# A change to a kernel

A Trainium2 kernel in raw Bass. Each change is traced through the code before it is run; then its result is given, and at the end why.

## The inputs

From the reference program:

~~~python
D_MODEL = 1024
BATCH = 1
SEQ = 1024
DEPTH = 1
CHUNK = 64
Q_BLOCK = 128
HEAD_DIM = 64
N_HEADS_A = 8
N_HEADS_B = 8
IDX_HEADS = 8
IDX_DIM = 64
TOPK_MAX = 256
ROPE_DIM = HEAD_DIM // 4
ROPE_THETA = 500000.0
N_GROUPS = 4
EXPERTS_PER_GROUP = 8
N_EXPERTS = N_GROUPS * EXPERTS_PER_GROUP
TOPK_IN_GROUP = 2
D_EXPERT = 512
EXPERT_BLOCK = 128
RMS_EPS = 1e-6
NEG_INF = -1e30
ATTN_SCALE = HEAD_DIM ** -0.5
IDX_SCALE = IDX_DIM ** -0.5
W_IN_SPLITS = (N_HEADS_A * HEAD_DIM, HEAD_DIM, HEAD_DIM, IDX_HEADS * IDX_DIM, IDX_DIM, IDX_HEADS,
               N_HEADS_B * HEAD_DIM, N_HEADS_B * HEAD_DIM, N_HEADS_B * HEAD_DIM, N_HEADS_B,
               D_MODEL, D_MODEL)
W_IN_COLS = sum(W_IN_SPLITS)
kernel_name = 'hybrid_dsa_fox_hiermoe_adaln_block'
_drawn_inputs = setup_inputs
def setup_inputs(seed: int = 0) -> dict:
    key = jax.random.key(seed)
    ks = jax.random.split(key, 24)
    L, D = DEPTH, D_MODEL
    def nrm(k, shape, scale):
        return jax.random.normal(k, shape, jnp.float32) * scale
    x = nrm(ks[0], (BATCH, SEQ, D), 1.0)
    c = nrm(ks[1], (BATCH, D), 1.0)
    start = jax.random.randint(ks[2], (BATCH, 1), 0, 64, dtype=jnp.int32) * CHUNK
    positions = (start + jnp.arange(SEQ, dtype=jnp.int32)[None, :]).astype(jnp.int32)
    return {
        'x': x,
        'c': c,
        'positions': positions,
        'w_mod': nrm(ks[3], (L, D, 6 * D), D ** -0.5),
        'b_mod': nrm(ks[4], (L, 6 * D), 0.02),
        'g_mix': 1.0 + nrm(ks[5], (L, D), 0.02),
        'w_in': nrm(ks[6], (L, D, W_IN_COLS), D ** -0.5),
        'b_forget': 2.0 + nrm(ks[7], (L, N_HEADS_B), 0.5),
        'w_out_a': nrm(ks[8], (L, N_HEADS_A * HEAD_DIM, D), (N_HEADS_A * HEAD_DIM) ** -0.5),
        'w_out_b': nrm(ks[9], (L, N_HEADS_B * HEAD_DIM, D), (N_HEADS_B * HEAD_DIM) ** -0.5),
        'w_out': nrm(ks[10], (L, D, D), D ** -0.5),
        'g_ffn': 1.0 + nrm(ks[11], (L, D), 0.02),
        'w_group': nrm(ks[12], (L, D, N_GROUPS), D ** -0.5),
        'b_group': nrm(ks[13], (L, N_GROUPS), 0.01),
        'w_router': nrm(ks[14], (L, D, N_EXPERTS), D ** -0.5),
        'b_router': nrm(ks[15], (L, N_EXPERTS), 0.01),
        'w_e_gate': nrm(ks[16], (L, N_EXPERTS, D, D_EXPERT), D ** -0.5),
        'w_e_up': nrm(ks[17], (L, N_EXPERTS, D, D_EXPERT), D ** -0.5),
        'w_e_down': nrm(ks[18], (L, N_EXPERTS, D_EXPERT, D), D_EXPERT ** -0.5),
        'g_final': 1.0 + nrm(ks[19], (D,), 0.02),
    }
def setup_inputs(seed=0):
    import zlib
    import numpy as np
    out = dict(_drawn_inputs(seed))
    spreads = {}
    factors = {'b_group': 6.754, 'b_router': 4.293, 'g_final': 2.839}
    for name, (base, spread) in spreads.items():
        noise = np.random.default_rng([zlib.crc32(name.encode()), seed]).standard_normal(out[name].shape)
        drawn = base * np.exp(spread * noise) if base else spread * noise
        out[name] = __import__('jax').numpy.asarray(drawn.astype(out[name].dtype))
    for name, factor in factors.items():
        out[name] = (out[name] * factor).astype(out[name].dtype)
    return out
~~~

## The kernel

This version passes the check below. Parts that the changes do not touch are left out, as marked.

~~~python
from contextlib import ExitStack
import numpy as np
import concourse.bass as bass
from concourse import mybir
# ... lines 5 to 10 stand in the diff
AX = mybir.AxisListType
ds = bass.ds
P = 128
D = 1024
S = 1024
KT = D // P
TT = S // P
HD = 64
# ... lines 19 to 25 left out
NG, EPG = 4, 8
NE = NG * EPG
FE = 512
NSEL = 2
NT = 2
TB = P // NT
DQ = D // NT
FQ = FE // NT
NX = DQ // P
NH_T = FQ // P
AHEAD = 2 * NT
SETS = 3
BLOCKS = (S * NSEL // TB + NE + AHEAD - 1) // AHEAD * AHEAD
RUN = S // TB
ROWS = BLOCKS + AHEAD
# ... lines 41 to 43 left out
U = 1024
# ... lines 45 to 52 left out
UNITS = [("b", p, b) for p in range(PAIRS) for b in range(TT - 1, -1, -1)]
UNITS += [("a", p, b) for p in range(PAIRS) for k in range(TT // 2) for b in (TT - 1 - k, k)]
N_B, N_U = PAIRS * TT, 2 * PAIRS * TT
TILES = [b for _, _, b in UNITS[N_B:N_B + TT]]
LEAD = 3
# ... lines 58 to 73 left out
class Tally:
    def __init__(self, sem):
        self.sem, self.n, self.i, self.per, self.n0 = sem, 0, None, 0, 0
    def up(self, ins, by=1):
        ins.then_inc(self.sem, by)
        self.n += by
        return self.now()
    def now(self):
        return self.n if self.i is None else self.i * self.per + self.n
# ... lines 83 to 88 left out
def build(nc, x, c, positions, w_mod, b_mod, g_mix, w_in, b_forget, w_out_a, w_out_b, w_out, g_ffn,
# ... lines 90 to 98 left out
    with ExitStack() as ctx:
# ... lines 100 to 103 left out
        ident = sb("ident", [P, P])
# ... lines 105 to 107 left out
        with nc.sbuf_tensor("arena", [P, 51 * U], F32) as arena:
            pass
        rounded = [sb(f"rounded{u}", [P, U], F32R) for u in range(51)]
        def at(u, n, shape=None):
            a = arena[:, int(u * U):int(u * U) + n]
            if shape is not None:
                names = " ".join(f"a{k}" for k in range(len(shape)))
                a = a.rearrange(f"p ({names}) -> p {names}", **{f"a{k}": s for k, s in enumerate(shape)})
            return a
        ps = ctx.enter_context(nc.psum_tensor("ps", [P, 8, 512], F32))
# ... lines 118 to 132 left out
        rstd = sm(TT)
# ... lines 134 to 192 left out
        gt1, sh2, a2, gt2 = acc[2:6]
# ... lines 194 to 196 left out
        mT = at(16, 8 * U, [KT, S])
# ... lines 198 to 202 left out
        x1 = at(0, 8 * U, [TT, D])
        ytmp = [at(42 + z, U) for z in range(2)]
        sqj = at(44, 512).bitcast(BF16)
        h2 = [at(49 + z, U) for z in range(2)]
        h2T = [at(24 + z, U, [KT, P]) for z in range(2)]
        wgr = at(44.5, KT * (NG + NE), [KT, NG + NE])
        bgr = ones[:, 0:NG + NE]
        lgt = small[:, late:late + TT * (NG + NE)].rearrange("p (t e) -> p t e", t=TT)
        doff = [26 * U]
        def dsp(n, shape=None):
            a = at(doff[0] / U, n, shape)
            doff[0] += n
            return a
        gmx, kmin, pgr, v1, v2, ee = (dsp(TT) for _ in range(6))
        g12 = dsp(2 * TT, [2, TT])
        key4, oh4, ex4 = (dsp(TT * NG, [TT, NG]) for _ in range(3))
        ein, key8 = (dsp(TT * EPG, [TT, EPG]) for _ in range(2))
# ... lines 220 to 227 stand in the diff
        i4, i8 = dsp(NG), dsp(EPG)
        ib, iq, part, trash = dsp(ROWS), dsp(P), dsp(1), dsp(1)
        dstf = dsp(2 * TT, [2, TT])
# ... lines 231 to 238 stand in the diff
        n_used = upper[:, 3 * NE:3 * NE + 1].bitcast(I32)
        w_gu = [at(u, 8 * U, [2, KT, FE]) for u in (8, 16, 0)]
        w_dn = [at(u, 4 * U, [FE // P, D]) for u in (34, 38, 28)]
# ... lines 242 to 272 left out
        h2_ok = sem("h2_ok")
        h2_out = [sem(f"h2_out{z}") for z in range(2)]
        h2t_ps = sem("h2t_ps")
        h2t_ok = sem("h2t_ok")
        r_in = sem("r_in")
        lg_ps = sem("lg_ps")
        lg_ok = sem("lg_ok")
# ... lines 280 to 285 left out
        m_ok = sem("m_ok")
        rank_ps = sem("rank_ps")
        hot_ok = sem("hot_ok")
        table_ps = sem("table_ps")
        table_ok = sem("table_ok")
        used_ok = sem("used_ok")
        wgu_in = [[sem(f"wgu_in{c}_{q}") for q in range(NT)] for c in range(SETS)]
# ... lines 293 to 343 left out
        dve_chain = sem("dve_chain")
# ... lines 345 to 386 left out
        def _(sp):
# ... lines 388 to 390 left out
            for n in range(4):
                sp.dma_start(mod1[n], w_mod_v[:, :, n * 512:(n + 1) * 512]).then_inc(mod_in[n], 16)
                if n == 1:
# ... lines 394 to 396 left out
                    sp.dma_start(bfb, b_forget[0:1, :].to_broadcast([P, NH])).then_inc(p_in, 16)
# ... lines 398 to 417 left out
            def bias_rows(p):
                for z in range(2):
                    sp.dma_start(bias[p % 2][z], cum_d[2 * p + z:2 * p + z + 1, :].to_broadcast([P, S])).then_inc(row_in[p % 2], 16)
# ... lines 421 to 437 left out
            for q in range(4):
                sp.dma_start(bmb[:, q, :], b_mod[0:1, (2 + q) * D:(3 + q) * D].to_broadcast([P, D])).then_inc(bmb_in, 16)
            sp.dma_start(gffn, g_ffn[0:1, :].to_broadcast([P, D])).then_inc(bmb_in, 16)
# ... lines 441 to 459 left out
            for t in range(TT):
                sp.dma_start(x1[:, t, :], x_v[t]).then_inc(x_in[t], 16)
            sp.dma_start(wgr[:, :, 0:NG], w_group[0].rearrange("(t q) n -> q t n", q=P), allow_slow_non_contiguous=True).then_inc(r_in, 16)
            sp.dma_start(wgr[:, :, NG:NG + NE], w_router[0].rearrange("(t q) n -> q t n", q=P), allow_slow_non_contiguous=True).then_inc(r_in, 16)
            sp.dma_start(bgr[:, 0:NG], b_group[0:1, :].to_broadcast([P, NG])).then_inc(r_in, 16)
            sp.dma_start(bgr[:, NG:NG + NE], b_router[0:1, :].to_broadcast([P, NE])).then_inc(r_in, 16)
            def weights_gu(c, e):
                for q in range(NT):
                    for j, w in enumerate((w_e_gate, w_e_up)):
                        sp.dma_start(w_gu[c][:, j, q * NX:(q + 1) * NX, :],
                                     w[0, ORDER[e]].rearrange("(q p t) n -> q p t n", q=NT, p=P)[q]).then_inc(wgu_in[c][q], 16)
            def weights_dn(c, e):
                sp.dma_start(w_dn[c].rearrange("p (q t) n -> p q t n", q=NT),
                             w_e_down[0, ORDER[e]:ORDER[e] + 1].rearrange("o (q p t) n -> p (o q) t n", q=NT, p=P)).then_inc(wdn_in[c], 16)
# ... lines 474 to 476 left out
            for t in range(TT):
                sp.wait_ge(x1_ok, 2 * t + 2)
# ... lines 479 to 485 stand in the diff
            sp.wait_ge(y_ps, 2 * TT)
            weights_gu(1, 1)
            weights_dn(1, 1)
# ... lines 489 to 495 stand in the diff
                free = sp.value_load(run_end[0:1, e - SETS:e - SETS + 1], min_val=1, max_val=BLOCKS)
                sp.wait_ge(gu_ps, free)
# ... lines 498 to 500 left out
            for e in range(SETS, NE):
                next_expert(e % SETS, e)
            sp.wait_ge(y_all, 1)
            for t in range(TT):
                sp.dma_start(x1[:, t, :], y_d[t * P:(t + 1) * P, :]).then_inc(x_in[t], 16)
            for t in range(TT):
                sp.wait_ge(f_ok, t + 1)
                sp.dma_start(out[0].rearrange("(t q) d -> t q d", q=P)[t], x1[:, t, :]).then_inc(out_ok, 16)
            sp.wait_ge(out_ok, 16 * TT)
        @block.gpsimd
        def _(pool):
            chain = Tally(pool_chain)
            def link(ins):
                pool.wait_ge(pool_chain, chain.up(ins))
            for j in range(HALF):
                pool.memset(invf[:, j:j + 1], float(np.float32(THETA) ** np.float32(-2 * j / ROPE))).then_inc(freq_ok, 1)
            for b in range(NSB):
                pool.memset(wm[:, b:b + 1], float(WB[B0 + b] - TOPK + 1)).then_inc(freq_ok, 1)
            pool.memset(ident[:], 0.0).then_inc(pool_chain, 1)
# ... lines 520 to 523 left out
            pool.affine_select(out=ident[:], in_=ident[:], compare_op=ALU.not_equal, fill=1.0, base=0,
                               pattern=[[-1, P]], channel_multiplier=1).then_inc(consts, 1)
            pool.affine_select(out=upper[:], in_=upper[:], compare_op=ALU.is_ge, fill=0.0, base=0,
                               pattern=[[1, P]], channel_multiplier=-1).then_inc(consts, 1)
            pool.wait_ge(p_in, 64)
            pool.wait_ge(consts, 3)
            for t in range(TT):
# ... lines 531 to 533 left out
                for j, col in enumerate((P_KI, P_KA)):
# ... lines 535 to 538 left out
                chain.up(pool.tensor_scalar(wi[:, t, :], kraw[t % 2][:, P_WI:P_WI + NH], float(np.float32(NH ** -0.5)), None, ALU.mult))
                pool.wait_ge(pool_chain, chain.now())
# ... lines 541 to 545 left out
            for n in range(N_B):
                _, p, b = UNITS[n]
# ... lines 548 to 551 left out
                for z in range(2):
                    diagonal = bias[p % 2][z][:, b * P:(b + 1) * P]
                    pool.affine_select(out=diagonal, in_=diagonal, compare_op=ALU.is_ge, fill=NEG, base=0,
                                       pattern=[[-1, P]], channel_multiplier=1).then_inc(mask_ok, 1)
            pool.wait_ge(yab_ps, 2 * KT)
            pool.wait_ge(x1_ok, 2 * TT)
# ... lines 558 to 569 stand in the diff
                pool.wait_ge(h2_out[z], 16 * TT // 2)
            def gather(b, q):
                pool.tensor_copy(idx_g[q], table[:, ds(b, 1), 0]).then_inc(idxg_ok, 1)
                pool.wait_ge(idxg_ok, b + 1)
                pool.sem_inc(stand, 1)
                pool.indirect_dma_start(xg[q], None, h2_q, bass.IndirectOffsetOnAxis(idx_g[q], 0)).then_inc(xg_in[q], 16)
            def scatter_rows(b, q):
                pool.tensor_copy(idx_s[q], table[:, ds(b, 1), 1:3].rearrange("p o f -> p (o f)")).then_inc(idxs_ok, 1)
# ... lines 578 to 583 stand in the diff
            used = pool.value_load(n_used[0:1, :], min_val=1, max_val=BLOCKS)
            pool.wait_ge(x1_out, 16 * (TT + 1))
            with pool.Fori(0, BLOCKS // AHEAD) as i:
                for q in range(AHEAD):
                    b, z = AHEAD * i + q, q % 2
                    with pool.If(b < used):
                        pool.wait_ge(xg_ok, b + 1)
                        pool.sem_inc(stand, 1)
                        gather(b + AHEAD, q)
                        pool.wait_ge(y_out[z], 8 * AHEAD * i + 16 * (q // 2))
                        pool.sem_inc(stand, 1)
# ... lines 595 to 598 left out
                        pool.sem_inc(stand, 1)
# ... lines 600 to 603 left out
            pool.sem_inc(y_all, 1)
        @block.scalar
        def _(act):
# ... lines 607 to 613 left out
            def turned_x(t):
                act.wait_ge(xt_ps, 2 * t + 1)
                act.activation(hT[:, 0:4, t * P:(t + 1) * P], ps[:, 2 * t % 6, :].rearrange("p (j m) -> p j m", j=4), ACT.Copy).then_inc(xt_act, 1)
            square(0)
            for t in range(TT):
# ... lines 619 to 621 left out
                act.activation(rstd[:, t:t + 1], ssq[:, t:t + 1], ACT.Sqrt).then_inc(sqrt_ok, 1)
# ... lines 623 to 625 left out
            for i, bank in enumerate((6, 4)):
                act.wait_ge(mrow_ps, i + 1)
                act.activation(mrow[i][0:1, :], ps[0:1, bank, :], ACT.Copy).then_inc(mrow_ok, 1)
# ... lines 629 to 636 left out
            def project_out(t):
# ... lines 638 to 642 left out
                act.activation(kraw[t % 2], ps[:, t % 2, 0:P_N], ACT.Copy).then_inc(q_copied, 1)
                act.activation(qtm[t % 2].rearrange("p h d -> p (h d)"), ps[:, 2 + t % 2, :], ACT.Copy).then_inc(q_copied, 1)
            def turned_out(t):
                act.wait_ge(it_ps, t + 1)
                act.activation(qiT[:, :, t * P:(t + 1) * P], ps[:, 4 + t % 2, :].rearrange("p (j m) -> p j m", j=4),
                               ACT.Copy).then_inc(it_copied, 1)
                act.activation(kT[:, :, t * P:(t + 1) * P], ps[:, 6 + t % 2, 0:2 * P].rearrange("p (j m) -> p j m", j=2),
                               ACT.Copy).then_inc(it_copied, 1)
# ... lines 651 to 659 left out
            for n in range(N_IU):
# ... lines 661 to 665 left out
                act.activation(relu[n % 2][:, 0:w], ps[:, b:b + 2, :].rearrange("p a b -> p (a b)")[:, 0:w], ACT.Relu,
                               scale=float(HD ** -0.5)).then_inc(relu_ok, 1)
            def pj_evac(p, g):
                act.wait_ge(pj_ps, 6 * p + g + 1)
                j, half = g // 2, g % 2
# ... lines 671 to 677 left out
                act.activation(dst, ps[:, 7, :], ACT.Copy, scale=float(HD ** -0.5) if j == 1 else 1.0).then_inc(pj_out, 1)
# ... lines 679 to 684 left out
            def scaled(n, z):
# ... lines 686 to 688 left out
                act.activation(buf, buf, ACT.Copy, scale=rinv[:, u:u + 1]).then_inc(n_done, 1)
            def turned(n, f):
# ... lines 691 to 694 left out
                act.activation(pT_of(n, g)[:, 0:2 * len(keys) * P], ps[:, 4 + k % 2, 0:2 * len(keys) * P], ACT.Copy).then_inc(pt_copied, 1)
            def qa_copy(i):
# ... lines 697 to 699 left out
                act.activation(atm[i % 2].rearrange("p h d -> p (h d)"), ps[:, 7, :], ACT.Copy).then_inc(qa_tm, 1)
            def qa_turned(i):
                k, t = qa_turn_at(i), TILES[i]
                act.wait_ge(t_done, k + 1)
                act.activation(qaT[:, :, t * P:(t + 1) * P], ps[:, 4 + k % 2, :].rearrange("p (j m) -> p j m", j=4), ACT.Copy).then_inc(pt_copied, 1)
            def high(kt):
# ... lines 706 to 709 left out
                act.activation(h_hi[kt], hT[:, kt, :], ACT.Copy).then_inc(hhi_ok, 1)
            for g in range(4):
                pj_evac(0, g)
            for n in range(-LEAD, N_U):
                if 1 <= n <= N_B:
                    _, p, b = UNITS[n - 1]
                    act.wait_ge(pv_done, GROUP_AT[n])
                    act.activation(oT[1][p][:, b * P:(b + 1) * P], ps[:, 6, 0:P], ACT.Copy).then_inc(o_done, 1)
# ... lines 718 to 737 left out
            def high_w(slot, n_in):
                act.wait_ge(wo_in[slot], n_in)
                for g in range(2):
                    act.activation(w_hi[slot][g], wO[slot][g].rearrange("q t n -> q (t n)"), ACT.Copy).then_inc(whi_ok, 1)
            act.wait_ge(t_done, TURN_AT[N_U])
            high_w(0, 64)
            high(KT - 1)
# ... lines 745 to 757 left out
            for t in range(TT + 1):
                if t < TT:
                    act.wait_ge(x1_ok, 2 * t + 2)
                    if t >= 1:
                        act.wait_ge(sq2_ok, t)
                    act.activation(sqj, x1[:, t, :], ACT.Square, accum_out=ssq[:, t:t + 1]).then_inc(sq2_ok, 1)
                    act.wait_ge(ms2_ok, t + 1)
# ... lines 765 to 774 stand in the diff
            act.activation(ee, ee, ACT.Exp).then_inc(d_e, 1)
            act.wait_ge(used_ok, 1)
            used = act.value_load(n_used[0:1, :], min_val=1, max_val=BLOCKS)
            def xt_copy(b):
                act.wait_ge(rows_ps, b + 1)
                act.activation(xT.rearrange("q a n -> q (a n)"), ps[:, 0, 0:DQ], ACT.Copy).then_inc(xt_c, 1)
# ... lines 781 to 783 left out
            def hid_turned(b):
                act.wait_ge(ht_ps, b + 1)
                act.activation(hidT.rearrange("q a n -> q (a n)"), ps[:, 4, 0:FQ], ACT.Copy).then_inc(ht_ok, 1)
            def row_copy(q, n):
                act.wait_ge(xg_in[q], n)
                act.activation(xrow, xg[q], ACT.Copy).then_inc(xg_ok, 1)
# ... lines 790 to 806 left out
            for t in range(TT):
# ... lines 808 to 810 left out
                act.activation(sqj, x1[:, t, :], ACT.Square, accum_out=ssq[:, t:t + 1]).then_inc(f_sq, 1)
                act.wait_ge(f_ms, t + 1)
                act.activation(rstd[:, t:t + 1], ssq[:, t:t + 1], ACT.Sqrt).then_inc(f_rt, 1)
        @block.tensor
        def _(pe):
# ... lines 816 to 877 left out
            for n in range(0, N_IU, 2):
# ... lines 879 to 882 left out
                for a in range(0, w, 512):
                    e = min(a + 512, w)
                    for z in range(2):
                        half = slice(z * HD, (z + 1) * HD)
# ... lines 887 to 890 left out
            def pj_group(p, g):
                j, half = g // 2, g % 2
# ... lines 893 to 906 left out
            def scores(n):
# ... lines 908 to 917 left out
                for a in range(0, WB[b], 512):
                    e = min(a + 512, WB[b])
                    for z in range(2):
                        half = slice(z * HD, (z + 1) * HD)
# ... lines 922 to 1006 left out
            with pe.Fori(0, KT // 2) as i:
                for z in range(4):
                    slot, half = z // 2, z % 2
                    w = wO[slot]
                    if half == 0:
                        pe.wait_ge(wo_in[slot], 64 * i + 64)
                    pe.wait_ge(mg_done, 4 * i + z + 1)
                    tok = slice(half * 512, (half + 1) * 512)
                    for g in range(2):
                        for kt in range(4):
                            m = pe.matmul(ps[:, 4 * half + 2 + g, :], w[2 + g][:, kt, :], oT[g][kt][:, tok], start=kt == 0, stop=kt == 3)
                    m.then_inc(yab_ps, 1)
                    if half == 0:
                        pe.wait_ge(wlo_ok, 4 * i + z + 2)
                    pe.wait_ge(hlo_ok, KT)
                    for g in range(2):
                        for kt in range(KT):
                            rows = slice(kt * P, (kt + 1) * P)
                            w_h, h_h = w_hi[slot][g][:, rows], h_hi[kt][:, tok]
                            for k, (a, b) in enumerate(((w_h, h_h), (w_h, h_lo[kt][:, tok]), (w_lo[slot][g][:, rows], h_h))):
# ... lines 1027 to 1032 stand in the diff
                        pe.wait_ge(mg_done, 2 * KT + 1 + t // 4)
                    for n in range(2):
                        if t >= 2:
                            pe.wait_ge(yt_ok, 2 * (t - 2) + n + 1)
                        for kt in range(KT):
                            if t == 0 and n == 0 and kt % 2 == 0:
# ... lines 1039 to 1072 stand in the diff
                pe.wait_ge(xg_ok, b + 1)
                rows_t = xrow.rearrange("r (p t) -> r t p", t=NX)
                for t in range(NX):
                    m = pe.transpose(ps[:, 0, t * P:(t + 1) * P], rows_t[:, t, :], ident[:])
                m.then_inc(rows_ps, 1)
            def gate_up(c, chunks):
                for k in chunks:
                    for o in range(NT):
                        m = pe.matmul(ps[o * TB:(o + 1) * TB, 2, 0:2 * FQ].rearrange("p (j n) -> p j n", j=2),
                                      xT[:, k % NX, k // NX * TB:(k // NX + 1) * TB], w_gu[c][:, :, k, o * FQ:(o + 1) * FQ],
                                      start=k == 0, stop=k == KT - 1)
                return m
            def hidden_turned(b):
                pe.wait_ge(hid_ok, b + 1)
                hid_t = hid.rearrange("r (p t) -> r t p", t=NH_T)
                for t in range(NH_T):
                    m = pe.transpose(ps[:, 4, t * P:(t + 1) * P], hid_t[:, t, :], ident[:])
                m.then_inc(ht_ps, 1)
            def down(b, c, loaded):
# ... lines 1092 to 1094 left out
                for k in range(FE // P):
                    for o in range(NT):
# ... lines 1097 to 1130 left out
            pe.sem_inc(ye_ok, 1)
# ... lines 1132 to 1143 left out
        def _(dve):
            chain = Tally(dve_chain)
            def link(ins):
                dve.wait_ge(dve_chain, chain.up(ins))
# ... lines 1148 to 1169 left out
            for t in range(TT):
# ... lines 1171 to 1174 left out
                dve.tensor_scalar(xs[:, t, :], xs[:, t, :], rstd[:, t:t + 1], None, ALU.mult).then_inc(xn_ok, 1)
# ... lines 1176 to 1196 left out
            dve.wait_ge(dve_chain, chain.now())
# ... lines 1198 to 1273 left out
            def count(op, thr):
                for b in range(NSB):
                    count_block(op, thr, b)
                dve.wait_ge(dve_chain, chain.now())
# ... lines 1278 to 1294 left out
            def bit_keep():
                dve.wait_ge(dve_chain, chain.now())
# ... lines 1297 to 1336 left out
            def out_a(n):
                _, p, b = UNITS[n]
# ... lines 1339 to 1341 left out
            def signs_back():
# ... lines 1343 to 1345 left out
                dve.wait_ge(dve_chain, chain.now())
# ... lines 1347 to 1370 left out
            def modulate(n):
                if n == 0:
                    dve.wait_ge(bmb_in, 80)
                half = slice((n % 2) * 512, (n % 2 + 1) * 512)
                dve.wait_ge(mbc_ps, n + 1)
                dve.tensor_tensor(acc[2 + n // 2][:, half], ps[:, 7, :], bmb[:, n // 2, half], ALU.add).then_inc(mbc_ok, 1)
            def modulate_a2():
                dve.wait_ge(mbc_ok, 8)
                dve.scalar_tensor_tensor(a2, a2, 1.0, gffn, ALU.add, ALU.mult).then_inc(mbc_ok, 1)
            def low(kt):
                dve.wait_ge(hhi_ok, kt + 1)
                dve.tensor_tensor(h_lo[kt], hT[:, kt, :], h_hi[kt].bitcast(F32), ALU.subtract).then_inc(hlo_ok, 1)
            def low_w(slot, n):
                for g in range(2):
                    dve.wait_ge(whi_ok, n + g + 1)
                    dve.tensor_tensor(w_lo[slot][g], wO[slot][g].rearrange("q t n -> q (t n)"), w_hi[slot][g].bitcast(F32), ALU.subtract).then_inc(wlo_ok, 1)
# ... lines 1387 to 1393 left out
            for n in range(-LEAD, N_U):
# ... lines 1395 to 1404 left out
                half = len(todo) // 2 if n + LEAD < N_B else 0
# ... lines 1406 to 1414 left out
            dve.wait_ge(dve_chain, chain.now())
            dve.sem_inc(mg_done, 2)
            def merge(i, more):
                for z in range(4):
# ... lines 1419 to 1426 left out
                    dve.wait_ge(dve_chain, chain.now())
# ... lines 1428 to 1435 left out
                merge(i, True)
                chain.leave(KT // 2 - 1)
            merge(KT // 2 - 1, False)
# ... lines 1439 to 1445 stand in the diff
                    dve.wait_ge(y_ps, 2 * t + n + 1)
                    if t >= 2:
                        dve.wait_ge(x1_ok, 2 * (t - 2) + n + 1)
# ... lines 1449 to 1452 left out
                    dve.tensor_tensor(x1[:, t, cols], x1[:, t, cols], ytmp[t % 2][:, cols], ALU.add).then_inc(x1_ok, 1)
                dve.wait_ge(sq2_ok, t + 1)
                dve.tensor_scalar(ssq[:, t:t + 1], ssq[:, t:t + 1], 1.0 / D, EPS, ALU.mult, ALU.add).then_inc(ms2_ok, 1)
                dve.wait_ge(sqrt2_ok, t + 1)
# ... lines 1457 to 1465 stand in the diff
            route_in(TT - 1)
            dve.wait_ge(dc_ok, 1)
            dve.wait_ge(lg_ok, TT)
            grp, exl = lgt[:, :, 0:NG], lgt[:, :, NG:NG + NE]
            def first_of_max(vals, n, top, key, iota, onehot):
                link(dve.tensor_reduce(top, vals, AX.X, ALU.max))
                link(dve.tensor_tensor(key, vals, top.unsqueeze(2).to_broadcast([P, TT, n]), ALU.is_equal))
# ... lines 1473 to 1478 stand in the diff
            link(dve.tensor_tensor(em4, exl.rearrange("q t (g e) -> q t g e", g=NG),
                                   oh4.unsqueeze(3).to_broadcast([P, TT, NG, EPG]), ALU.mult))
            link(dve.tensor_reduce(ein, em.rearrange("q t (e g) -> q t e g", g=NG), AX.X, ALU.add))
# ... lines 1482 to 1484 left out
            dve.tensor_tensor(ee, v2, v1, ALU.subtract).then_inc(d_sub, 1)
            for k in range(2):
# ... lines 1487 to 1499 stand in the diff
            link(dve.tensor_scalar(v1, ee, 1.0, None, ALU.add))
            link(dve.tensor_tensor(pgr, pgr, v1, ALU.mult))
            link(dve.reciprocal(g12[:, 0, :], pgr))
            link(dve.tensor_tensor(g12[:, 1, :], g12[:, 0, :], ee, ALU.mult))
            dve.wait_ge(rank_ps, 1)
            link(dve.tensor_scalar(nbi.bitcast(I32), ps[:, 1, 0:NE], float(TB - 1), None, ALU.add))
            link(dve.tensor_scalar(nbi.bitcast(I32), nbi.bitcast(I32), TB.bit_length() - 1, None, ALU.logical_shift_right))
            link(dve.tensor_scalar(nbf, nbi.bitcast(I32), 1.0, None, ALU.max))
            link(dve.tensor_tensor_scan(pend, nbf, nbf, 0.0, ALU.add, ALU.bypass))
# ... lines 1509 to 1515 stand in the diff
            for k in range(2):
                chain.up(dve.tensor_reduce(dstf[:, k, :], ohe[k], AX.X, ALU.add))
            dve.wait_ge(dve_chain, chain.now())
# ... lines 1519 to 1552 stand in the diff
            def silu(b, z):
                dve.wait_ge(gexp_e, b + 1)
                taken = chain.up(dve.tensor_copy(gu, ps[:, 2, 0:FQ]))
                plus = chain.up(dve.tensor_scalar(sg[z], sg[z], 1.0, None, ALU.add))
                dve.wait_ge(dve_chain, taken)
                dve.tensor_tensor(gu, gu, ps[:, 2, FQ:2 * FQ], ALU.mult).then_inc(gu_free, 1)
                dve.wait_ge(dve_chain, plus)
# ... lines 1560 to 1580 left out
            for t in range(TT):
# ... lines 1582 to 1584 left out
                dve.reciprocal(rstd[:, t:t + 1], rstd[:, t:t + 1]).then_inc(yt_ok, 1)
                dve.wait_ge(yt_ok, 2 * TT + t + 1)
                dve.scalar_tensor_tensor(x1[:, t, :], x1[:, t, :], rstd[:, t:t + 1], gfin, ALU.mult, ALU.mult).then_inc(f_ok, 1)
# ... lines 1588 to 1608 left out
~~~

## The check

Each version is built for the chip and then run in the instruction-level simulator with its race detector on. The run must end, and the outputs must be finite and agree with the reference within bounds. A version can fail by a data race, a semaphore race, a deadlock, NaN or inf, wrong values, a read of memory that it has not written, or a refusal by the build. The simulator fills memory that was never written with NaN and refuses most reads of bytes that still belong to an earlier tile.

## Change 1, to the kernel above

~~~diff
--- before.py
+++ after.py
@@ -5,6 +5,7 @@
 F32 = mybir.dt.float32
 F32R = mybir.dt.float32r
 BF16 = mybir.dt.bfloat16
+F16 = mybir.dt.float16
 I32 = mybir.dt.int32
 ALU = mybir.AluOpType
 ACT = mybir.ActivationFunctionType
@@ -220,8 +221,7 @@
         oh8 = [dsp(TT * EPG, [TT, EPG]) for _ in range(2)]
         em = dsp(TT * NE, [TT, NE])
         ohe = [dsp(TT * NE, [TT, NE]) for _ in range(2)]
-        mb = dsp(TT * NE // 2).bitcast(BF16).rearrange("q (t e) -> q t e", t=TT)
-        mx = dsp((TT + 1) * NE // 2).bitcast(BF16).rearrange("q (t e) -> q t e", t=TT + 1)
+        mb, mx, later = (dsp((TT + 1) * NE // 2).bitcast(BF16).rearrange("q (e t) -> q e t", t=TT + 1) for _ in range(3))
         strict = dsp(P // 2).bitcast(BF16)
         oneb = dsp(P // 2).bitcast(BF16)
         nbi, nbf, pst, pend = (dsp(NE) for _ in range(4))
@@ -231,8 +231,13 @@
         tokf = dsp(2 * TT, [2, TT])
         dsti, slot_q, slot_b = (dsp(2 * TT).bitcast(I32) for _ in range(3))
         free_row, own_row = dsp(ROWS), dsp(ROWS)
-        in_slot = at(42, 2 * TT * P, [2 * TT, P])
-        in_block = dsp(2 * TT * 3 * ROWS, [2 * TT, 3, ROWS])
+        rest = [dsp(2 * TT) for _ in range(2)]
+        doff[0] = 28.25 * U
+        in_slot = dsp(TT * P).bitcast(F16).rearrange("q (j s) -> q j s", s=P)
+        owned = dsp(TT * ROWS).bitcast(F16).rearrange("q (j b) -> q j b", b=ROWS)
+        named = dsp(TT * ROWS).bitcast(F16).rearrange("q (j b) -> q j b", b=ROWS)
+        weighed = dsp(3 * TT * ROWS).bitcast(F16).rearrange("q (j f b) -> q j f b", f=3, b=ROWS)
+        weight_part = [dsp(TT).bitcast(BF16) for _ in range(3)]
         assert doff[0] <= 33.5 * U, doff[0] / U
         table = at(33.5, ROWS * 4, [ROWS, 4]).bitcast(I32)
         run_end, run_at, run_len = (upper[:, k * NE:(k + 1) * NE].bitcast(I32) for k in range(3))
@@ -479,7 +484,7 @@
                 sp.dma_start(y_d[t * P:(t + 1) * P, :], x1[:, t, :]).then_inc(x1_out, 16)
                 if t == 0:
                     sp.dma_start(y_d[S:S + P, :], x1[:, t, :]).then_inc(x1_out, 16)
-                sp.wait_ge(h2_ok, t + 1)
+                sp.wait_ge(h2_ok, 2 * t + 2)
                 sp.dma_start(h2_d[t * P:(t + 1) * P, :], h2[t % 2]).then_inc(h2_out[t % 2], 16)
             sp.wait_ge(x1_ok, 2 * TT)
             sp.dma_start(gfin, g_final.rearrange("(o n) -> o n", o=1).to_broadcast([P, D])).then_inc(gf_in, 16)
@@ -489,7 +494,7 @@
             sp.wait_ge(x1_out, 16 * (TT + 1))
             sp.wait_ge(sq2_ok, TT)
             weights_gu(2, 2)
-            sp.wait_ge(table_ok, 1)
+            sp.wait_ge(table_ok, 2)
             weights_dn(2, 2)
             sp.wait_ge(used_ok, 1)
             def next_expert(c, e):
@@ -558,12 +563,14 @@
             pool.wait_ge(sq2_ok, TT)
             chain.up(pool.memset(strict, 1.0))
             chain.up(pool.memset(oneb, 1.0))
+            link(pool.memset(later, 1.0))
+            chain.up(pool.memset(later[:, :, 0:1], 0.0))
             chain.up(pool.iota(i4, [[1, NG]], base=0, channel_multiplier=0, allow_small_or_imprecise_dtypes=True))
             chain.up(pool.iota(i8, [[1, EPG]], base=0, channel_multiplier=0, allow_small_or_imprecise_dtypes=True))
             chain.up(pool.iota(ib, [[1, ROWS]], base=0, channel_multiplier=0, allow_small_or_imprecise_dtypes=True))
             chain.up(pool.iota(iq, [[0, NT], [1, TB]], base=0, channel_multiplier=0, allow_small_or_imprecise_dtypes=True))
-            chain.up(pool.iota(trash, [[1, 1]], base=S * NT, channel_multiplier=1, allow_small_or_imprecise_dtypes=True))
-            link(pool.iota(tokf, [[0, 2], [P * NT, TT]], base=0, channel_multiplier=NT, allow_small_or_imprecise_dtypes=True))
+            chain.up(pool.iota(trash, [[1, 1]], base=S * NT + NT, channel_multiplier=1, allow_small_or_imprecise_dtypes=True))
+            link(pool.iota(tokf, [[0, 2], [P, TT]], base=1, channel_multiplier=1, allow_small_or_imprecise_dtypes=True))
             pool.affine_select(out=strict, in_=strict, compare_op=ALU.is_gt, fill=0.0, base=0,
                                pattern=[[1, P]], channel_multiplier=-1).then_inc(dc_ok, 1)
             for z in range(2):
@@ -578,6 +585,7 @@
             pool.wait_ge(table_ok, 1)
             for q in range(AHEAD):
                 gather(q, q)
+            pool.wait_ge(table_ok, 2)
             for q in range(2):
                 scatter_rows(q, q)
             pool.wait_ge(used_ok, 1)
@@ -765,10 +773,11 @@
                     act.activation(rstd[:, t:t + 1], ssq[:, t:t + 1], ACT.Sqrt).then_inc(sqrt2_ok, 1)
                 if t >= 1:
                     u = t - 1
-                    act.wait_ge(h2t_ps, u + 1)
-                    if u >= 2:
-                        act.wait_ge(lg_ps, u - 1)
-                    act.activation(h2T[u % 2].rearrange("q a n -> q (a n)"), ps[:, 4:6, :].rearrange("q a n -> q (a n)"), ACT.Copy).then_inc(h2t_ok, 1)
+                    for h in range(2):
+                        act.wait_ge(h2t_ps, 2 * u + h + 1)
+                        if u >= 2:
+                            act.wait_ge(lg_ps, u - 1)
+                        act.activation(h2T[u % 2][:, 4 * h:4 * h + 4, :].rearrange("q a n -> q (a n)"), ps[:, 4 + h, :], ACT.Copy).then_inc(h2t_ok, 1)
             act.wait_ge(g_sub, 1)
             act.activation(ex4, ex4, ACT.Exp).then_inc(g_e, 1)
             act.wait_ge(d_sub, 1)
@@ -1027,6 +1036,25 @@
                                 m = pe.matmul(ps[:, 4 * half + g, :], a, b,
                                               start=kt == 0 and k == 0, stop=kt == KT - 1 and k == 2)
                     m.then_inc(g_ps, 1)
+            def h2_turned(u):
+                for h in range(2):
+                    pe.wait_ge(h2_ok, 2 * u + h + 1)
+                    if u >= 1:
+                        pe.wait_ge(h2t_ok, 2 * u - 1 + h)
+                    for j in range(4):
+                        kt = 4 * h + j
+                        m = pe.transpose(ps[:, 4 + h, j * P:(j + 1) * P], h2[u % 2][:, kt * P:(kt + 1) * P], ident[:])
+                    m.then_inc(h2t_ps, 1)
+            def router_logits(u):
+                if u == 0:
+                    pe.wait_ge(r_in, 64)
+                if u >= 2:
+                    pe.wait_ge(lg_ok, u - 1)
+                for kt in range(KT):
+                    if kt % 4 == 0:
+                        pe.wait_ge(h2t_ok, 2 * u + kt // 4 + 1)
+                    m = pe.matmul(ps[:, 6 + u % 2, 0:NG + NE], h2T[u % 2][:, kt, :], wgr[:, kt, :], start=kt == 0, stop=kt == KT - 1)
+                m.then_inc(lg_ps, 1)
             for t in range(TT + 2):
                 if t < TT:
                     if t % 4 == 0:
@@ -1039,34 +1067,27 @@
                                 pe.wait_ge(wout_in[kt // 2], 16)
                             m = pe.matmul(ps[:, 2 * (t % 2) + n, :], mT[:, kt, t * P:(t + 1) * P], wout[:, kt, n * 512:(n + 1) * 512], start=kt == 0, stop=kt == KT - 1)
                         m.then_inc(y_ps, 1)
+                if t == TT:
+                    router_logits(TT - 2)
                 if 1 <= t <= TT:
-                    u = t - 1
-                    pe.wait_ge(h2_ok, u + 1)
-                    if u >= 1:
-                        pe.wait_ge(h2t_ok, u)
-                    for kt in range(KT):
-                        m = pe.transpose(ps[:, 4 + kt // 4, (kt % 4) * P:(kt % 4 + 1) * P], h2[u % 2][:, kt * P:(kt + 1) * P], ident[:])
-                    m.then_inc(h2t_ps, 1)
-                if t >= 2:
-                    u = t - 2
-                    if u == 0:
-                        pe.wait_ge(r_in, 64)
-                    pe.wait_ge(h2t_ok, u + 1)
-                    if u >= 1:
-                        pe.wait_ge(lg_ok, u)
-                    for kt in range(KT):
-                        m = pe.matmul(ps[:, 6, 0:NG + NE], h2T[u % 2][:, kt, :], wgr[:, kt, :], start=kt == 0, stop=kt == KT - 1)
-                    m.then_inc(lg_ps, 1)
+                    h2_turned(t - 1)
+                if t >= 2 and t != TT:
+                    router_logits(min(t - 2, TT - 1))
             pe.wait_ge(m_ok, 1)
             pe.wait_ge(dc_ok, 1)
-            mxf = mx.rearrange("q t e -> q (t e)")
-            pe.matmul(ps[:, 0, 0:TT * NE], strict, mb.rearrange("q t e -> q (t e)"), start=True, stop=False)
-            pe.matmul(ps[:, 0, 0:TT * NE], oneb, mxf[:, 0:TT * NE], start=False, stop=True)
-            pe.matmul(ps[:, 1, 0:NE], oneb, mxf[:, TT * NE:], start=True, stop=True).then_inc(rank_ps, 1)
+            ranks = ps[:, 0, 0:TT * NE].rearrange("q (e t) -> q e t", t=TT)
+            pe.matmul(ranks, strict, mb[:, :, 1:TT + 1], start=True, stop=False)
+            pe.matmul(ranks, oneb, mx[:, :, 0:TT], start=False, stop=True)
+            pe.matmul(ps[:, 1, 0:NE], oneb, mx[:, :, TT], start=True, stop=True).then_inc(rank_ps, 1)
             for j in range(2 * TT):
                 if j % TT == 0:
                     pe.wait_ge(hot_ok, 1 + j // TT)
-                m = pe.matmul(ps[:, 2, 0:3 * ROWS], in_slot[:, j, :], in_block[:, j].rearrange("q f b -> q (f b)"), start=j == 0, stop=j == 2 * TT - 1)
+                m = pe.matmul(ps[:, 2, 0:ROWS], in_slot[:, j, :], named[:, j, :], start=j == 0, stop=j == 2 * TT - 1)
+            m.then_inc(table_ps, 1)
+            pe.wait_ge(hot_ok, 3)
+            for j in range(2 * TT):
+                m = pe.matmul(ps[:, 3, 0:3 * ROWS], in_slot[:, j, :], owned[:, 0:3] if j < 0 else weighed[:, j].rearrange("q f b -> q (f b)"),
+                              start=j == 0, stop=j == 2 * TT - 1)
             m.then_inc(table_ps, 1)
             pe.wait_ge(used_ok, 1)
             def rows_turned(b):
@@ -1439,7 +1460,7 @@
             dve.wait_ge(r_in, 64)
             def route_in(u):
                 dve.wait_ge(lg_ps, u + 1)
-                dve.tensor_tensor(lgt[:, u, :], ps[:, 6, 0:NG + NE], bgr, ALU.add).then_inc(lg_ok, 1)
+                dve.tensor_tensor(lgt[:, u, :], ps[:, 6 + u % 2, 0:NG + NE], bgr, ALU.add).then_inc(lg_ok, 1)
             for t in range(TT):
                 for n in range(2):
                     cols = slice(n * 512, (n + 1) * 512)
@@ -1457,9 +1478,13 @@
                 link(dve.reciprocal(rstd[:, t:t + 1], rstd[:, t:t + 1]))
                 if t >= 2:
                     dve.wait_ge(h2_out[t % 2], 16 * (t // 2))
-                    dve.wait_ge(h2t_ps, t - 1)
-                link(dve.scalar_tensor_tensor(h2[t % 2], x1[:, t, :], rstd[:, t:t + 1], a2, ALU.mult, ALU.mult))
-                dve.tensor_tensor(h2[t % 2], h2[t % 2], sh2, ALU.add).then_inc(h2_ok, 1)
+                    dve.wait_ge(h2t_ps, 2 * (t - 1))
+                halves = (slice(0, 512), slice(512, 1024))
+                for h in halves:
+                    chain.up(dve.scalar_tensor_tensor(h2[t % 2][:, h], x1[:, t, h], rstd[:, t:t + 1], a2[:, h], ALU.mult, ALU.mult))
+                for k, h in enumerate(halves):
+                    dve.wait_ge(dve_chain, chain.now() - 1 + k)
+                    dve.tensor_tensor(h2[t % 2][:, h], h2[t % 2][:, h], sh2[:, h], ALU.add).then_inc(h2_ok, 1)
                 if t >= 2:
                     route_in(t - 2)
             route_in(TT - 2)
@@ -1473,6 +1498,9 @@
                 link(dve.scalar_tensor_tensor(key, key, -2.0 * n, iota.unsqueeze(1).to_broadcast([P, TT, n]), ALU.mult, ALU.add))
                 link(dve.tensor_reduce(kmin, key, AX.X, ALU.min))
                 link(dve.tensor_tensor(onehot, key, kmin.unsqueeze(2).to_broadcast([P, TT, n]), ALU.is_equal))
+            for k in range(NT):
+                chain.up(dve.memset(part[k * TB:(k + 1) * TB, :], float(k - NT)))
+            chain.up(dve.memset(mb[:, :, 0:1], 0.0))
             first_of_max(grp, NG, gmx, key4, i4, oh4)
             dve.tensor_tensor(ex4, grp, gmx.unsqueeze(2).to_broadcast([P, TT, NG]), ALU.subtract).then_inc(g_sub, 1)
             em4 = em.rearrange("q t (e g) -> q t g e", g=NG)
@@ -1487,13 +1515,9 @@
                 chain.up(dve.tensor_tensor(ohe[k].rearrange("q t (e g) -> q t g e", g=NG), oh4.unsqueeze(3).to_broadcast([P, TT, NG, EPG]),
                                            oh8[k].unsqueeze(2).to_broadcast([P, TT, NG, EPG]), ALU.mult))
             dve.wait_ge(dve_chain, chain.now())
-            chain.up(dve.memset(mx[:, 0, :], 0.0))
-            link(dve.tensor_tensor(mb, ohe[0], ohe[1], ALU.add))
-            for t in range(TT):
-                m = dve.tensor_tensor(mx[:, t + 1, :], mx[:, t, :], mb[:, t, :], ALU.add)
-                if t < TT - 1:
-                    link(m)
-            m.then_inc(m_ok, 1)
+            link(dve.tensor_tensor(mb[:, :, 1:TT + 1].rearrange("q e t -> q t e"), ohe[0], ohe[1], ALU.add))
+            dve.tensor_tensor_scan(mx.rearrange("q e t -> q (e t)"), later.rearrange("q e t -> q (e t)"),
+                                   mb.rearrange("q e t -> q (e t)"), 0.0, ALU.mult, ALU.add).then_inc(m_ok, 1)
             dve.wait_ge(g_e, 1)
             link(dve.tensor_reduce(pgr, ex4, AX.X, ALU.add))
             dve.wait_ge(d_e, 1)
@@ -1509,7 +1533,7 @@
             link(dve.tensor_tensor(pst, pend, nbf, ALU.subtract))
             chain.up(dve.tensor_copy(run_at, pst))
             link(dve.tensor_scalar(pst, pst, float(TB), None, ALU.mult))
-            link(dve.tensor_tensor(em, ps[:, 0, 0:TT * NE].rearrange("q (t e) -> q t e", t=TT), pst.unsqueeze(1).to_broadcast([P, TT, NE]), ALU.add))
+            link(dve.tensor_tensor(em, ps[:, 0, 0:TT * NE].rearrange("q (e t) -> q t e", t=TT), pst.unsqueeze(1).to_broadcast([P, TT, NE]), ALU.add))
             for k in range(2):
                 chain.up(dve.tensor_tensor(ohe[k], ohe[k], em, ALU.mult))
             dve.wait_ge(dve_chain, chain.now())
@@ -1519,34 +1543,50 @@
             link(dve.tensor_copy(dsti, dstf.rearrange("q k t -> q (k t)")))
             chain.up(dve.tensor_scalar(slot_q, dsti, TB - 1, None, ALU.bitwise_and))
             link(dve.tensor_scalar(slot_b, dsti, TB.bit_length() - 1, None, ALU.logical_shift_right))
-            link(dve.tensor_tensor(in_block[:, :, 0, :], ib.unsqueeze(1).to_broadcast([P, 2 * TT, ROWS]),
-                                   slot_b.unsqueeze(2).to_broadcast([P, 2 * TT, ROWS]), ALU.is_equal))
-            for f, what in enumerate((tokf, g12)):
-                chain.up(dve.tensor_tensor(in_block[:, :, 1 + f, :], in_block[:, :, 0, :],
-                                           what.rearrange("q k t -> q (k t)").unsqueeze(2).to_broadcast([P, 2 * TT, ROWS]), ALU.mult))
+            def one_hot(out, iota, index, n, items):
+                return dve.tensor_tensor(out, iota.unsqueeze(1).to_broadcast([P, items, n]),
+                                         index.unsqueeze(2).to_broadcast([P, items, n]), ALU.is_equal)
+            def over_blocks(out, what):
+                return dve.tensor_tensor(out, owned, what.unsqueeze(2).to_broadcast([P, 2 * TT, ROWS]), ALU.mult)
+            link(one_hot(owned, ib, slot_b, ROWS, 2 * TT))
+            chain.up(over_blocks(named, tokf.rearrange("q k t -> q (k t)")))
             for k in range(2):
-                m = dve.tensor_tensor(in_slot[:, k * TT:(k + 1) * TT, :], iq.unsqueeze(1).to_broadcast([P, TT, P]),
-                                      slot_q[:, k * TT:(k + 1) * TT].unsqueeze(2).to_broadcast([P, TT, P]), ALU.is_equal)
+                half = slice(k * TT, (k + 1) * TT)
+                m = one_hot(in_slot[:, half, :], iq, slot_q[:, half], P, TT)
                 if k == 0:
                     link(m)
                     dve.sem_inc(hot_ok, 1)
                 else:
                     m.then_inc(hot_ok, 1)
+            chain.up(dve.tensor_copy(run_end, pend))
+            chain.up(dve.tensor_copy(run_len, nbf))
+            link(dve.tensor_copy(n_used, pend[:, NE - 1:NE]))
+            dve.sem_inc(used_ok, 1)
+            dve.wait_ge(table_ps, 1)
+            token = ps[:, 2, 0:ROWS]
+            link(dve.tensor_scalar(own_row, token, float(NT), part, ALU.mult, ALU.add))
+            link(dve.tensor_scalar(free_row, token, 0.0, None, ALU.is_equal))
+            chain.up(dve.tensor_scalar(table[:, :, 0], own_row, 0.0, None, ALU.max))
+            link(dve.scalar_tensor_tensor(table[:, :, 1], free_row, trash, own_row, ALU.mult, ALU.add))
+            dve.sem_inc(table_ok, 1)
+            g = g12.rearrange("q k t -> q (k t)")
+            link(dve.tensor_scalar(rest[0], g, 128.0, None, ALU.mult))
+            link(dve.tensor_copy(weight_part[0], rest[0]))
+            for k in range(2):
+                link(dve.tensor_tensor(rest[1 - k], rest[k], weight_part[k], ALU.subtract))
+                link(dve.tensor_copy(weight_part[k + 1], rest[1 - k]))
+            for f in range(3):
+                chain.up(over_blocks(weighed[:, :, f, :], weight_part[f]))
+            dve.wait_ge(dve_chain, chain.now())
+            dve.sem_inc(hot_ok, 1)
             for k in range(NT):
                 chain.up(dve.tensor_copy(gt2q[k * TB:(k + 1) * TB, :], gt2[k * TB:(k + 1) * TB, k * DQ:(k + 1) * DQ]))
-                chain.up(dve.memset(part[k * TB:(k + 1) * TB, :], float(k)))
-            chain.up(dve.tensor_copy(run_end, pend))
-            chain.up(dve.tensor_copy(run_len, nbf))
-            chain.up(dve.tensor_copy(n_used, pend[:, NE - 1:NE]))
-            dve.wait_ge(dve_chain, chain.now())
-            dve.sem_inc(used_ok, 1)
-            dve.wait_ge(table_ps, 1)
-            owned, token, weight = (ps[:, 2, f * ROWS:(f + 1) * ROWS] for f in range(3))
-            link(dve.tensor_scalar(own_row, token, part, None, ALU.add))
-            link(dve.tensor_scalar(free_row, owned, -1.0, 1.0, ALU.mult, ALU.add))
-            chain.up(dve.tensor_copy(table[:, :, 0], own_row))
-            chain.up(dve.tensor_copy(table[:, :, 2].bitcast(F32), weight))
-            link(dve.scalar_tensor_tensor(table[:, :, 1], free_row, trash, own_row, ALU.mult, ALU.add))
+            dve.wait_ge(table_ps, 2)
+            high, middle, low = (ps[:, 3, f * ROWS:(f + 1) * ROWS] for f in range(3))
+            chain.up(dve.tensor_copy(free_row, low))
+            link(dve.tensor_copy(own_row, middle))
+            link(dve.tensor_tensor(own_row, high, own_row, ALU.add))
+            link(dve.tensor_tensor(table[:, :, 2].bitcast(F32), own_row, free_row, ALU.add))
             dve.sem_inc(table_ok, 1)
             dve.wait_ge(used_ok, 1)
             used = dve.value_load(n_used[0:1, :], min_val=1, max_val=BLOCKS)
~~~

### Trace

1. Hunks in order.
   - F16 added.
   - `mb`, `mx` become [e, t] with 9 columns, and `later` is new.
   - `in_slot` moves from 42U and becomes F16. `rest`, `owned`, `named`, `weighed`, `weight_part` are new, with `doff[0]` reset to 28.25U.
   - SP waits `h2_ok` 2t+2 and `table_ok` 2.
   - Pool: `later` memsets, new `trash` and `tokf` bases, a second `table_ok` wait.
   - ACT copies h2T by halves from banks 4 and 5.
   - PE: `h2_turned`, `router_logits` with banks 6 and 7, rank matmuls on new views, the table split over banks 2 and 3.
   - DVE: `route_in` bank, h2 by halves, `part` and `mb` memsets, a scan for `mx`, table and weights in two phases.

2. Router pipeline. Does the halved turn count agree? `h2_turned(u)` waits `h2_ok` 2u+h+1 and `h2t_ok` 2u-1+h. At u=1, h=0 that needs 1, the first half of tile 0; at u=7, h=1 it needs 14, all of tiles 0 to 6. ACT waits `h2t_ps` 2u+h+1. DVE reuses h2 at tile t after `h2t_ps` 2(t-1): t=2 needs 2, both halves of tile 0. SP stores a tile after 2t+2. `chain.now() - 1 + k` waits for each half's first operation in turn. The counts agree.

3. Can this order hang? PE calls the router for tiles 0 to 5 at t=2 to 7, tile 6 at t=8 before turning tile 7, and tile 7 at t=9. DVE's `route_in(t-2)` needs `lg_ps` t-1, which PE reaches after turning tile t-1; that needs `h2_ok` 2t, given in DVE's previous trip. The bank-6/7 pair is reused after `lg_ok` u-1, which is `route_in(u-2)`. h2T is rewritten after `lg_ps` u-1, the last reader of that buffer. No cycle.

4. Ranks. `later` is 1 except column 0, so the scan restarts at each expert: state = 0·state + `mb[:, :, 0]` = 0. Then `mx[e, t]` is the sum of tiles before t, and `mx[e, TT]` the total. Values stay at most 8, exact in BF16. Pool writes `later` before the `dc_ok` increment, and DVE waits `dc_ok` 1. Column 0 of `mb` is memset by DVE, with later links raising the chain count past it. The rank output is [e, t], and its reader uses the same order. Right values.

5. Token table. `tokf` is P·t + q + 1, at most 1024, exact in F16. A token gives 2(t+1) + (k-2) = 2t+k, the old row. An empty slot gives 0 and a negative `own_row`; `trash` base S·NT+NT makes the sum land on S·NT + q + k, a spare row in `y_d`. Column 0 is clamped at 0. Bank 2 takes 68 columns and bank 3 takes 204, both under 512. `owned[:, 0:3] if j < 0` never takes its first arm.

6. Space from 26U, in words:
   - six `dsp(TT)` 48; g12 → 64; key4, oh4, ex4 → 160; ein, key8 → 288; oh8 → 416; em → 672; ohe → 1184;
   - mb, mx, later at 144 each → 1616; strict, oneb → 1744; nbi to pend → 1872; i4, i8 → 1884;
   - ROWS: S·NSEL/TB = 32, plus 32 gives 64 BLOCKS, plus 4 is 68. ib → 1952; iq → 2080; part, trash → 2082; dstf → 2098; tokf → 2114; dsti, slot_q, slot_b → 2162; free_row, own_row → 2298;
   - `rest[0]` 2298 to 2313, `rest[1]` 2314 to 2329.

   Then `doff[0] = 28.25 * U` is word 2304. The reset goes backwards by 26 words. The end, 2304 + 1024 + 544 + 544 + 1632 + 24 = 6072 words, is below 33.5U (7680), so the assert sees nothing. `arena` is one tensor, so no allocator stands between the views.

7. Does the overlap of `rest` with `in_slot` matter? `in_slot` is [16, 128] F16, so words 2304 to 2329 hold j=0, slots 0 to 51. DVE writes both halves of `in_slot` and raises `hot_ok` to 2; PE forms the token table and increments `table_ps`; DVE waits `table_ps` 1. That first table is intact. Then `link(dve.tensor_scalar(rest[0], g, 128.0, ...))` and the two subtractions overwrite those bytes. `hot_ok` becomes 3, and PE reads `in_slot[:, 0, :]` again as the stationary operand of the weight matmuls. Every access is ordered by a semaphore, so there is no race, only replaced data.

8. What does PE read? `rest[1]` ends as 128·g minus its BF16 rounding, about 14 or 15 significant bits. `rest[1]` starts at word 2314, so its lower halves are slots 20, 22, ..., 50. The lower half of such an fp32 holds the trailing mantissa bits in its high bits: bit 15 is one mantissa bit and bits 14 to 10 the next five. Read as F16, five ones there is inf or NaN. That happens in about 1 in 40 words. Over 128 partitions nearly every one of those 16 slot columns meets it; over 2048 words some occurrence is practically certain. The upper halves stay finite, since an fp32 exponent of such a residual is far from that pattern.

9. Where does it go? The matmul contracts over partitions, so one NaN or inf in column s multiplies all 204 moving elements of that partition. Most are zero, and inf·0 is NaN too. Row s of bank 3 becomes NaN. DVE copies it via `free_row` and `own_row` into `table[:, :, 2]`, the routing weight for that slot in every block. Finiteness is lost before any expert's result is weighed.

10. Scale, a separate place: `rest[0]` is 128·g, split into three parts, and the last lines only add `high`, `middle` and `low`. No changed line divides by 128, where the old `weight` was g itself. The consumer lines are left out and unchanged, so the weights would also be 128 times too large.

11. Neighbours. `weight_part` is BF16, written by DVE. `named` and `weighed` have F16 on both matmul operands. `gt2q` is still written on DVE before the second `table_ok`. `n_used` is written and linked before `used_ok`. Pool gathers after `table_ok` 1 and scatters after 2; SP overwrites 28U only after `table_ok` 2, behind both tables. No earlier stop appears.

12. Weighing. The build and the routing pipeline should hold. The weight table reads a stationary operand whose first 52 columns were replaced by residual bits, which as F16 contain NaN and inf. The missing 1/128 would give finite wrong values alone, but the non-finite rows appear at the weight matmul, earlier. NaN is the expected first failure, with wrong values next.

Verdict before the run: it produces NaN or inf (chance of passing: 3 in 100).

### Result

The version produced NaN or inf.

~~~text
NonfiniteError: arena has 17 nan elements, 0.103759765625%
~~~

## Trying a fix

Steps 6 to 8 found it: 17 elements at 0.103759765625% means 16384 elements, the 128 × 128 stationary `in_slot[:, 0, :]` inside `arena`, overwritten through `rest`. `rest` needs space after `weight_part`. Step 10's missing division by 128 is mended at the weight sum.

~~~diff
--- before.py
+++ after.py
@@ -232,5 +232,4 @@
         dsti, slot_q, slot_b = (dsp(2 * TT).bitcast(I32) for _ in range(3))
         free_row, own_row = dsp(ROWS), dsp(ROWS)
-        rest = [dsp(2 * TT) for _ in range(2)]
         doff[0] = 28.25 * U
         in_slot = dsp(TT * P).bitcast(F16).rearrange("q (j s) -> q j s", s=P)
@@ -239,4 +238,5 @@
         weighed = dsp(3 * TT * ROWS).bitcast(F16).rearrange("q (j f b) -> q j f b", f=3, b=ROWS)
         weight_part = [dsp(TT).bitcast(BF16) for _ in range(3)]
+        rest = [dsp(2 * TT) for _ in range(2)]
         assert doff[0] <= 33.5 * U, doff[0] / U
         table = at(33.5, ROWS * 4, [ROWS, 4]).bitcast(I32)
@@ -1587,5 +1587,6 @@
             link(dve.tensor_copy(own_row, middle))
             link(dve.tensor_tensor(own_row, high, own_row, ALU.add))
-            link(dve.tensor_tensor(table[:, :, 2].bitcast(F32), own_row, free_row, ALU.add))
+            link(dve.tensor_tensor(own_row, own_row, free_row, ALU.add))
+            link(dve.tensor_scalar(table[:, :, 2].bitcast(F32), own_row, 1.0 / 128.0, None, ALU.mult))
             dve.sem_inc(table_ok, 1)
             dve.wait_ge(used_ok, 1)
~~~

The earlier views end at word 2298, below the reset to 2304, and `rest` now ends at 6104, below 32U and the assert's limit, so `in_slot` stays one-hot. The added multiplication by 1/128 is exact and linked before `table_ok` reaches 2. The main risk is an overlap with a left-out buffer, since gathers now start after `table_ok` 1, while `g12` and the weight views are still in use. Chance of passing: 88 in 100.

The patched version passed the check.

The run confirms that the three hunks, two that move `rest` and one that adds the scale, pass together; the patched version was not run on a chip. Moving `rest` cures the overlap and gives up no part of the change. The 1/128 step adds one linked DVE operation; no run tested it alone, and its need rests partly on left-out consumers of the weight. The end test still checks only the upper limit, so `assert doff[0] <= 28.25 * U` before the reset is another place to mend.

## Why change 1 failed

The rule is that views cut by hand from one arena are kept apart only by their offsets, so a reset of `doff[0]` may go below the end of an earlier view only if neither view is written while the other's data is still to be read. The sizes in the code decide it. Before the change `in_slot` stood at 42U, outside the `dsp` run, that run had no reset, and one group of matmuls was the only reader of `in_slot`.

A chip would be harmed too (not run): the code overwrites the one-hot data in order, so the weight sums use wrong bytes.

The 128 scale is a separate fault by the code: a scale applied before the split has to be taken out again, and before the change the table took g itself. No run shows this fault alone.

The trace in hindsight. The forecast was right. Step 6 decided it by adding up the space, step 7 gives the order, with `in_slot` read again after `hot_ok` 3, and step 8 the bit patterns; its 1 in 40 covers inf and NaN, about 3 in 128 if the residual bits are spread uniformly, while the message counts only the NaN, about 1 in 128 on that estimate. The size in the message likely settles where the values appear: the checker objects to the operand, before the table result of step 9. Step 10's scale follows from the printed lines up to the table, and its effect rests partly on left-out consumers.

To carry over. When a hand-kept offset into one arena is reset, add up everything placed before it and test the lower end as well as the upper, then, where views share bytes, look for any read of one that comes after a write of the other.
